# A change to a kernel

A Trainium2 kernel in Tile. Each change is traced through the code before it is run; then its result is given, and at the end why.

## The inputs

From the reference program:

~~~python
D_MODEL = 1024
BATCH = 1
SEQ = 512
DEPTH = 1
DEC_BATCH = 8
DEC_SEQ = 1
PAST_LEN = 2048
PAGE_SIZE = 128
RET_DK = 256
RET_HEADS = D_MODEL // RET_DK
RET_DV = 2 * RET_DK
RET_QK = RET_HEADS * RET_DK
RET_V = RET_HEADS * RET_DV
RET_CHUNK = 128
ROPE_BASE = 10000.0
ATT_GROUPS = ((128, 1), (512, 4), (2048, 16))
N_GROUPS = len(ATT_GROUPS)
ATT_HPG = 4
ATT_HD = 128
ATT_HEADS = N_GROUPS * ATT_HPG
ATT_W = ATT_HEADS * ATT_HD
ATT_OUT = ATT_HPG * ATT_HD
ATT_STREAM_WIN = 128
FFN_HIDDEN = -(-8 * D_MODEL // (3 * 256)) * 256
EPS = 1e-6
IN_WIDTHS = (RET_QK, RET_QK, RET_V, RET_V, ATT_W, ATT_W, ATT_W, D_MODEL, D_MODEL)
IN_TOTAL = sum(IN_WIDTHS)
IN_SPLIT_IDX = tuple(int(c) for c in np.cumsum(IN_WIDTHS)[:-1])
kernel_name = "retnet_longnet_gated_hybrid"
_drawn_inputs = setup_inputs
def setup_inputs(seed: int = 0) -> dict:
    key = jax.random.key(seed)
    ks = jax.random.split(key, 16)
    nrm = jax.random.normal
    f32 = jnp.float32
    return {
        "x_prompt": nrm(ks[0], (BATCH, SEQ, D_MODEL), f32),
        "x_sample": nrm(ks[1], (DEC_BATCH, DEC_SEQ, D_MODEL), f32),
        "state_ret": 0.1 * nrm(ks[2], (DEPTH, DEC_BATCH, RET_HEADS, RET_DK, RET_DV), f32),
        "cache_kv_w128": nrm(ks[3], (DEPTH, DEC_BATCH, min(ATT_GROUPS[0][0], PAST_LEN), 2, ATT_HPG, ATT_HD), f32),
        "cache_kv_w512": nrm(ks[4], (DEPTH, DEC_BATCH, min(ATT_GROUPS[1][0], PAST_LEN), 2, ATT_HPG, ATT_HD), f32),
        "cache_kv_w2048": nrm(ks[5], (DEPTH, DEC_BATCH, min(ATT_GROUPS[2][0], PAST_LEN), 2, ATT_HPG, ATT_HD), f32),
        "ln1_g": 1.0 + 0.02 * nrm(ks[6], (DEPTH, D_MODEL), f32),
        "w_in": nrm(ks[7], (DEPTH, D_MODEL, IN_TOTAL), f32) * D_MODEL ** -0.5,
        "ret_gn_g": 1.0 + 0.02 * nrm(ks[8], (DEPTH, RET_V), f32),
        "w_pa": nrm(ks[9], (DEPTH, RET_V, D_MODEL), f32) * RET_V ** -0.5,
        "w_pb": nrm(ks[10], (DEPTH, ATT_OUT, D_MODEL), f32) * ATT_OUT ** -0.5,
        "w_o": nrm(ks[11], (DEPTH, D_MODEL, D_MODEL), f32) * D_MODEL ** -0.5,
        "ln2_g": 1.0 + 0.02 * nrm(ks[12], (DEPTH, D_MODEL), f32),
        "w_ffn_in": nrm(ks[13], (DEPTH, D_MODEL, 2 * FFN_HIDDEN), f32) * D_MODEL ** -0.5,
        "w_ffn_out": nrm(ks[14], (DEPTH, FFN_HIDDEN, D_MODEL), f32) * FFN_HIDDEN ** -0.5,
        "lnf_g": 1.0 + 0.02 * nrm(ks[15], (D_MODEL,), f32),
    }
def setup_inputs(seed=0):
    import zlib
    import numpy as np
    out = dict(_drawn_inputs(seed))
    spreads = {}
    factors = {'ret_gn_g': 8.0,
     'ln2_g': 4.059,
     'lnf_g': 8.016,
     'cache_kv_w128': 4.132,
     'cache_kv_w512': 4.227,
     'cache_kv_w2048': 4.32}
    for name, (base, spread) in spreads.items():
        noise = np.random.default_rng([zlib.crc32(name.encode()), seed]).standard_normal(out[name].shape)
        drawn = base * np.exp(spread * noise) if base else spread * noise
        out[name] = __import__('jax').numpy.asarray(drawn.astype(out[name].dtype))
    for name, factor in factors.items():
        out[name] = (out[name] * factor).astype(out[name].dtype)
    return out
~~~

## The kernel

This version passes the check below. Parts that the changes do not touch are left out, as marked.

~~~python
from collections import deque
from contextlib import ExitStack
import concourse.bass as bass
import concourse.tile as tile
from concourse import mybir
from concourse._compat import with_exitstack
F32 = mybir.dt.float32
F32R = mybir.dt.float32r
AF = mybir.ActivationFunctionType
ALU = mybir.AluOpType
AX = mybir.AxisListType
PSUM = bass.MemoryType.PSUM
DRAM = bass.MemoryType.DRAM
EPS = 1e-6
T, NS, C, D = 512, 8, 520, 1024
HF, HT = 260, 256
RH, DK, DV = 4, 256, 512
AH, HD = 4, 128
DILS = (1, 4, 16)
NFF = 22
NSUB = 194
CHUNKS = ((0, 8), (8, 8), (16, 6))
LAST = [(c, k) for k0 in (0, 4) for c in range(2) for k in range(k0, min(k0 + 4, 6))]
LAST[8:] = [(0, 4), (1, 4), (0, 5), (1, 5)]
INQ = (6, 7, 9, 10, 11, 13, 14, 15, 17, 18, 19, 21)
FFSEQ = []
for (a_, n_), ahead_ in zip(CHUNKS, (1, 1, 0)):
    FFSEQ += [("in", i_, i_ in INQ) for i_ in range(a_ and a_ + 1, a_ + n_ + ahead_)]
    FFSEQ += [("out", c_, True) for c_ in range(0, 8, 2) if ahead_]
QUADS = {128 + 2 * i_: 4 for i_, e_ in enumerate(FFSEQ) if e_[2]}
GAMMA = [1.0 - 2.0 ** (-5.0 - h) for h in range(RH)]
@with_exitstack
def tile_hybrid_layer(
    ctx: ExitStack,
# ... lines 35 to 37 left out
):
# ... lines 39 to 42 left out
    V, A, G_, PE, SP = nc.vector, nc.scalar, nc.gpsimd, nc.tensor, nc.sync
    cpool = ctx.enter_context(tc.tile_pool(name="cpool", bufs=1))
    wpool = ctx.enter_context(tc.tile_pool(name="wpool", bufs=3))
    bpool = ctx.enter_context(tc.tile_pool(name="bpool", bufs=1))
    dpool = ctx.enter_context(tc.tile_pool(name="dpool", bufs=1, space=DRAM))
    pmain = ctx.enter_context(tc.tile_pool(name="pmain", bufs=2, space=PSUM))
    pside = ctx.enter_context(tc.tile_pool(name="pside", bufs=3, space=PSUM))
    ctx.enter_context(tc.manual_schedule())
    def open_pool(name, side):
        return tc.alloc_tile_pool(name=name, bufs=1, side=side, reuse_waits="tile")
    def halves(ap):
        return ap.rearrange("p (f c) -> p f c", f=2)
    def tokv(ap):
        return halves(ap)[:, :, :HT]
    def smpv(ap):
        return halves(ap)[:, :, HT:HF]
    def tcol(t):
        return t + (4 if t >= HT else 0)
    def f32(ap):
        return ap.bitcast(F32)
    rp = open_pool("rp", "right")
    vec = cpool.tile([128, 40], F32, name="vec")
    warm = cpool.tile([128, 1], F32, name="warm")
# ... lines 66 to 68 left out
    om = rp.tile([128, NS, 32], F32, name="om")
    G_.memset(om, 0.0)
    G_.memset(om.rearrange("p b m -> p (b m)")[:, ::33], 1.0)
    xa = rp.tile([128, 4, C], F32, tag="g", name="xa")
    xb = [rp.tile([128, C], F32, tag="st", bufs=8, name=f"xb{i}") for i in range(4)]
    xraw = [xa[:, k, :] for k in range(4)] + xb
    cst = cpool.tile([128, 276], F32, name="cst")
# ... lines 76 to 80 left out
    g1v, g2v, gfv, gnv = vec[:, 0:8], vec[:, 8:16], vec[:, 16:24], vec[:, 24:40]
    tracks = {"P": deque(), "S": deque(), "Q": deque()}
    pattern = ["P"]
    tick = [0]
    delayed = []
    def later(n, fn):
        delayed.append([n, fn])
    def run_delayed(all_=False):
        for e in list(delayed):
            e[0] -= 1
            if all_ or e[0] <= 0:
                delayed.remove(e)
                e[1]()
    def step(name):
        q = tracks[name]
        while q:
            try:
                next(q[0])
                return
            except StopIteration:
                q.popleft()
    def pump():
        run_delayed()
        for name in pattern[tick[0] % len(pattern)]:
            step(name)
        tick[0] += 1
    def drain(name=None, all_=True):
        for nm in (name,) if name else ("P", "S", "Q"):
            while tracks[nm]:
                run_delayed()
                step(nm)
        if not name:
            run_delayed(True)
    def push(name, gen):
        tracks[name].append(gen)
        return gen
    def finish(name, gen):
        while gen in tracks[name]:
            run_delayed()
            step(name)
    raw, split, qsum = {}, {}, {}
# ... lines 122 to 131 left out
    NRAW = 4
    AHEAD = 5
    def load_sub(s):
        if s < NSUB:
            raw[s] = wpool.tile([128, 1024], F32, tag="raw", bufs=NRAW, name=f"raw{s}")
            SP.dma_start(raw[s], wall[s])
    def left(b):
        kind, s, j = blocks[b]
        if kind == "p":
            return raw[s][:, 512 * j:512 * j + 512]
        w = 128 * QUADS[s]
        t, i = ((s, 1), ("q", 0), (s + 1, 0), (s + 1, 1), ("q", 1), ("q", 0), (s, 0))[j]
        return (qsum[s] if t == "q" else raw[t])[:, i * w:(i + 1) * w]
    def block_sum(b):
# ... lines 146 to 149 left out
        if j == 1:
            qsum[s] = home[0].tile([128, 1024], F32, tag="qq", name=f"qq{s}")
# ... lines 152 to 158 left out
    def block_tiles(b):
        w = 128 * QUADS[blocks[b][1]] if blocks[b][0] == "q" else 512
        split[b] = tuple(wpool.tile([128, 512], F32R, tag=t, bufs=6, name=f"{t}{b}")[:, :w] for t in ("wh", "wl"))
        return split[b]
# ... lines 163 to 166 left out
        def low():
            V.tensor_tensor(l, r, f32(h), op=ALU.subtract)
            kind, s, j = blocks[b]
            if kind == "p" and j == 1:
                load_sub(s + NRAW)
            elif kind == "q" and j == 6:
                load_sub(s + NRAW)
                load_sub(s + 1 + NRAW)
        later(2, low)
    def advance(t):
        while done["add"] < min(t + AHEAD + 2, len(blocks)):
            b = done["add"]
            done["add"] += 1
            block_sum(b)
        while done["hi"] < min(t + AHEAD + 1, len(blocks)):
            b = done["hi"]
            done["hi"] += 1
            block_hi(b)
    tr = rp.tile([128, 2, C], F32, name="tr")
    for s in range(2):
        raw[s] = wpool.tile([128, 1024], F32, tag="raw", bufs=NRAW, name=f"raw{s}")
# ... lines 188 to 202 left out
    def product(pm, n, k, nk, src, fs):
        h, l = split[bid[n // 8, n % 8 // 4]]
        j = n % 4
        wh, wl = h[:, j * 128:(j + 1) * 128], l[:, j * 128:(j + 1) * 128]
        xh, xl = src(k)
        for w, x, first, last in ((wh, xh, k == 0, False), (wh, xl, False, False), (wl, xh, False, k == nk - 1)):
            for f in fs:
                PE.matmul(pm[:, f, :HF], w, x[f] if isinstance(x, tuple) else x[:, f * HF:(f + 1) * HF], start=first, stop=last)
    def begin(n):
        if n % 4 == 0:
            advance(bid[n // 8, n % 8 // 4])
    turn = {"next": 0, "busy": 1}
    def bank_pair(i):
        while True:
            t = pmain.tile([128, 2, 512], F32, tag="pm", name="pm")
            turn["next"] ^= 1
            if turn["next"] != i:
                return t
    def free_pair():
        turn["busy"] ^= 1
        return bank_pair(turn["busy"])
    def unit(nk, src, evac=None):
        pm = free_pair()
        for k in range(nk):
            n = pos[0]
            pos[0] += 1
            begin(n)
            product(pm, n, k, nk, src, (0, 1))
            pump()
        if evac:
            evac(pm[:, :, :HF])
        return pm[:, :, :HF]
    SEVEN = ((0, 0), (1, 3), (0, 4), (2, 1), (0, 5), (1, 2), (0, 6))
# ... lines 236 to 241 left out
        for _ in range(2):
# ... lines 243 to 262 left out
    def sbank(name="sp"):
        return pside.tile([128, 512], F32, tag="s", name=name)
    def abank(name="acc"):
        return pside.tile([128, 512], F32, tag="acc", bufs=1, name=name)
    def pe_T(out, in_, n=128):
        PE.transpose(out, in_, ident[:n, :n])
    BL = 65
    def rstd_rows(pool, ssq, rows, ncol, n, tag):
        v = pool.tile([128, 8], F32, tag=tag + "v", bufs=2, name="v")
        V.tensor_scalar(v[:rows, :ncol], ssq, 1.0 / n, EPS, op0=ALU.mult, op1=ALU.add)
        r = pool.tile([128, 8], F32, tag=tag + "r", bufs=2, name="r")
        G_.tensor_tensor(r[:rows, :ncol], v[:rows, :ncol], mhalf[:rows].to_broadcast([rows, ncol]), op=ALU.pow)
        return r
    def bcast_cols(out, r, rows, ncol):
        for j in range(ncol):
            PE.matmul(out[:, j, :], r[:rows, j:j + 1].to_broadcast([rows, 128]), ident[:rows, :rows],
                      start=True, stop=True)
    X0 = bpool.tile([128, 16, C], F32R, tag="bg", name="X0")
    X = bpool.tile([128, 16, C], F32R, tag="bx", name="X")
    def tmp(name="t"):
        return rp.tile([128, C], F32, tag="t", bufs=6, name=name)
# ... lines 284 to 287 left out
    def x0_split(k):
        A.activation(X0[:, k, :], xraw[k], AF.Copy, scale=g1v[:, k:k + 1])
        V.scalar_tensor_tensor(X0[:, 8 + k, :], xraw[k], g1v[:, k:k + 1], f32(X0[:, k, :]), op0=ALU.mult,
                               op1=ALU.subtract)
# ... lines 292 to 294 left out
    def w_split(s, i):
        (h, l), r = split[2 * s + i], left(2 * s + i)
        A.activation(h, r, AF.Copy)
        V.tensor_tensor(l, r, f32(h), op=ALU.subtract)
# ... lines 299 to 309 left out
    rs1 = rp.tile([128, C], F32, tag="rs", name="rs1")
    sqa = rp.tile([128, 2, C], F32, tag="kth", name="sqa")
# ... lines 312 to 317 left out
        for _ in range(13):
# ... lines 319 to 328 left out
        for _ in range(9):
# ... lines 330 to 335 left out
        for _ in range(6):
# ... lines 337 to 343 left out
    def norm_rot(tens, which):
        for t, rv in ((tens[which], tokv(rs1)), (tens[which + "s"], smpv(rs1))):
            for i in range(2):
                G_.tensor_tensor(halves(t[:, i, :]), halves(t[:, i, :]), rv, op=ALU.mult)
    def gen_xnorm():
        def parts(k, xn):
            A.activation(X[:, k, :], xn, AF.Copy)
            later(2, lambda: V.tensor_tensor(X[:, 8 + k, :], xn, f32(X[:, k, :]), op=ALU.subtract))
# ... lines 352 to 362 left out
    def x0src(k):
        return X0[:, k, :], X0[:, 8 + k, :]
    def xsrc(k):
        return X[:, k, :], X[:, 8 + k, :]
    SCO = (0, 512, 896, 1152)
    scs = [rp.tile([128, 1408], F32R, name=f"sc{i}") for i in range(2)]
    for i in range(2):
        G_.memset(f32(scs[i][:, 1152:1280]), 0.0)
    vd = [dpool.tile([8, DV], F32, name=f"vd{h}") for h in range(RH)]
    before = None
    for h in range(RH):
        Dt = rp.tile([128, T], F32, tag="Dt", bufs=1, name="Dt")
        A.dma_start(Dt, dmat[:, h, :])
        tens = {}
        def rot(which):
            st = {}
            cosv, sinv = halves(tr[:, 0, :]), halves(tr[:, 1, :])
            def ev0(pm):
                a, b = tmp("ra"), tmp("rb")
                V.tensor_tensor(halves(a), pm, cosv, op=ALU.mult)
                V.tensor_tensor(halves(b), pm, sinv, op=ALU.mult)
                st["a"], st["b"] = a, b
            def ev1(pm):
                a, b = st["a"], st["b"]
                full = rp.tile([128, 2, T], F32, tag=which + "T", name=which + "T")
                smp = rp.tile([128, 2, NS], F32, tag=which + "s", bufs=2, name=which + "s")
# ... lines 389 to 391 left out
                V.tensor_tensor(halves(d), pm, cosv, op=ALU.mult)
                for i, (u, w, op) in enumerate(((a, c, ALU.subtract), (b, d, ALU.add))):
                    V.tensor_tensor(halves(full[:, i, :]), tokv(u), tokv(w), op=op)
                    V.tensor_tensor(halves(smp[:, i, :]), smpv(u), smpv(w), op=op)
                if which == "k":
                    V.tensor_scalar(smp, smp, DK ** -0.5, None, op0=ALU.mult)
                tens[which], tens[which + "s"] = full, smp
            return ev0, ev1
        def gen_scores(h, tens, Dt):
            kt = [rp.tile([128, 4, DK], F32R, tag="kt" + i, name="kt" + i) for i in "hl"]
# ... lines 402 to 404 left out
            for x, i in ((q, "h"), (k, "l")):
                p = rp.tile([128, 4, T], F32R, tag="v" + i, bufs=1, name="p" + i)
                hi, lo = p[:, 0:2, :], p[:, 2:4, :]
                A.activation(hi, x, AF.Copy)
                later(3, lambda x=x, hi=hi, lo=lo: V.tensor_tensor(lo, x, f32(hi), op=ALU.subtract))
                parts.append((hi, lo))
                yield
            (qh, ql), (kh, kl) = parts
            for _ in range(3 if h else 8):
                yield
            for jb in range(4):
                n = T - 128 * jb
# ... lines 417 to 419 left out
                for i, (dt, x, y) in enumerate(mm):
                    PE.matmul(sp[:, :T - i0], x[:, dt, jb * 128:(jb + 1) * 128], y[:, dt, i0:], start=i == 0,
                              stop=i == len(mm) - 1)
                yield
                sp = sp[:, jb * 128 - i0:]
                t = tmp("sc")
                o = SCO[jb] + (128 if jb == 3 else 0)
                hi, lo = scs[0][:, o:o + n], scs[1][:, o:o + n]
                V.tensor_tensor(t[:, :n], sp[:, :n], Dt[:, :n], op=ALU.mult)
                A.activation(hi, t[:, :n], AF.Copy)
                later(2, lambda hi=hi, lo=lo, t=t, n=n: V.tensor_tensor(lo, t[:, :n], f32(hi), op=ALU.subtract))
            tens["v"] = [rp.tile([128, 4, DV], F32R, tag="v" + i, bufs=1, name="v" + i) for i in "hl"]
            for jp in range(2):
# ... lines 433 to 442 left out
                for i in range(2):
                    jb = 2 * jp + i
                    V.scalar_tensor_tensor(kt[1][:, jb, :], sp[:, i * 256:(i + 1) * 256], kdec[:, h, jb:jb + 1],
                                           f32(kt[0][:, jb, :]), op0=ALU.mult, op1=ALU.subtract)
        def gen_vT(h, c, vT, tens):
            yield
            sp = sbank()
            for jb in range(4):
                pe_T(sp[:, jb * 128:(jb + 1) * 128], vT[:, tcol(128 * jb):tcol(128 * jb) + 128])
            yield
            spv = sp.rearrange("p (j c) -> p j c", j=4)
            hi, lo = (v[:, :, c * 128:(c + 1) * 128] for v in tens["v"])
            A.activation(hi, spv, AF.Copy)
            yield
            V.tensor_tensor(lo, spv, f32(hi), op=ALU.subtract)
        def gen_out(h, tens):
            v, kt = tens["v"], tens["kt"]
            three = ((0, 0), (0, 1), (1, 0))
            acc = rp.tile([128, T], F32, tag="rs", name="ssa")
            for c in range(4):
                sp = sbank()
                for jb in range(4):
                    i0 = min(jb * 128, HT)
                    for x, y in three:
                        PE.matmul(sp[:, i0:], v[x][:, jb, c * 128:(c + 1) * 128], scs[y][:, SCO[jb]:SCO[jb] + T - i0],
                                  start=jb == 0 and x == y, stop=jb == 3 and x == 1)
                    if jb == 0:
                        yield
                yield
                if c == 0:
                    A.activation(acc, sp, AF.Square)
                else:
                    sq = tmp("sq")
                    A.activation(sq[:, :T], sp, AF.Square)
                    later(2, lambda sq=sq: G_.tensor_tensor(acc, acc, sq[:, :T], op=ALU.add))
                V.scalar_tensor_tensor(tokv(GT[:, 4 * h + c, :]), halves(sp), gnv[:, 4 * h + c:4 * h + c + 1],
                                       tokv(tens["g"][:, c, :]), op0=ALU.mult, op1=ALU.mult)
            tens["gdone"] = True
            for dt in range(2):
                sp = sbank()
                for jb in range(4):
                    for x, y in three:
                        PE.matmul(sp, kt[x][:, jb, dt * 128:(dt + 1) * 128], v[y][:, jb, :], start=jb == 0 and x == y,
                                  stop=jb == 3 and x == 1)
                    if jb % 2:
                        yield
                sf = tmp("sf")
                A.activation(sf[:, :DV], sp, AF.Copy)
                yield
                later(2, lambda sf=sf, dt=dt: SP.dma_start(s_p[0, 0, h, dt * 128:(dt + 1) * 128, :], sf[:, :DV]))
            sp = sbank()
            for j in range(4):
                PE.matmul(sp[:, j:j + 1], acc[:, j * 128:(j + 1) * 128], ones1, start=True, stop=True)
            yield
            r = rstd_rows(rp, sp[:, :4], 128, 4, DV, "gn")
            for _ in range(4):
                yield
            rs = sbank("rs")
            bcast_cols(rs.rearrange("p (j c) -> p j c", c=128), r[:, :4], 128, 4)
            yield
            for c in range(4):
                o = tokv(GT[:, 4 * h + c, :])
                V.tensor_tensor(o, o, halves(rs), op=ALU.mult)
                if c % 2:
                    yield
        def gen_sample(h, tens):
# ... lines 509 to 516 left out
            def load_state(i):
                if i < 2 * NS:
                    sts[i] = rp.tile([128, DV], F32, tag="st", bufs=8, name="st")
                    SP.dma_start(sts[i], state[0, i // 2, h, i % 2 * 128:i % 2 * 128 + 128, :])
            def load_v(b):
                if b < NS:
                    vbs[b] = rp.tile([128, DV], F32, tag="vb", bufs=2, name="vb")
                    SP.dma_start(vbs[b], vd[h][b:b + 1, :].to_broadcast([128, DV]))
            kvs = {}
            def outer(i):
                if i < 2 * NS:
                    b, dt = divmod(i, 2)
                    kvs[i] = tmp("kv")
                    A.activation(kvs[i][:, :DV], vbs[b], AF.Copy, scale=ks[:, dt, b:b + 1])
            ys = {}
            def store(i):
                SP.dma_start(s_s[0, i // 2, h, i % 2 * 128:i % 2 * 128 + 128, :], sts[i])
                later(6, lambda: load_state(i + 8))
            def first(i):
                b = i // 2
                ys[b] = rp.tile([128, DV], F32, tag="y", bufs=4, name="y")
                A.activation(ys[b], sts[i], AF.Copy, scale=qs[:, 0, b:b + 1])
                later(2, lambda: store(i))
            def second(i):
                b = i // 2
                V.scalar_tensor_tensor(ys[b], sts[i], qs[:, 1, b:b + 1], ys[b], op0=ALU.mult, op1=ALU.add)
                later(2, lambda: store(i))
# ... lines 544 to 556 left out
            for i in range(2 * NS):
# ... lines 558 to 562 left out
                later(1, lambda i=i, f=second if dt else first: f(i))
                yield
                if i % 8 == 7:
                    for _ in range(3):
                        yield
                    for bb in range(b - 3, b + 1):
                        j = bb % 4
# ... lines 570 to 580 left out
            os_ = rp.tile([128, 2, 32], F32, tag="os", name="os")
# ... lines 582 to 587 left out
            ss = rp.tile([128, NS], F32, tag="ss", bufs=1, name="ss")
# ... lines 589 to 627 left out
        tens["vs"] = rp.tile([128, 4, NS], F32, tag="vs", bufs=2, name="vs")
        def v_units():
            for c in range(4):
                def ev_v(pm, c=c):
                    vT = tmp("vT")
                    if h == 0:
                        V.tensor_tensor(halves(vT), pm, halves(rs1), op=ALU.mult)
                        V.tensor_copy(halves(tens["vs"][:, c, :]), smpv(vT))
                    else:
                        A.activation(halves(vT), pm, AF.Copy)
                        V.tensor_copy(halves(tens["vs"][:, c, :]), pm[:, :, HT:HF])
                    push("P", gen_vT(h, c, vT, tens))
                unit(8, src, ev_v)
        def g_units():
            while h and not before["gdone"]:
                run_delayed()
                step("P")
            tens["g"] = rp.tile([128, 4, C], F32, tag="g", bufs=1, name="g")
            tens["gs"] = rp.tile([128, 4, NS], F32, tag="gs", bufs=2, name="gs")
            for c in range(4):
                def ev_g(pm, c=c, tens=tens):
                    g = tens["g"][:, c, :]
                    A.activation(halves(g), pm, AF.Silu)
                    later(1, lambda: V.tensor_copy(halves(tens["gs"][:, c, :]), smpv(g)))
                unit(8, xsrc, ev_g)
        def start_sample():
            if h:
                finish("S", gs)
            return push("S", gen_sample(h, tens))
        if h == 0:
            v_units()
            drain("S")
            GT = bpool.tile([128, 16, C], F32, tag="bg", name="GT")
            gs = start_sample()
            g_units()
        elif h < RH - 1:
            g_units()
            v_units()
            gs = start_sample()
        else:
            v_units()
            gs = start_sample()
            g_units()
        push("P", gen_out(h, tens))
        before = tens
        pattern[:] = ["PS", "P", "PS"] if h == RH - 2 else ["P", "S", "P", "PS", "P", "S"]
    SG = {}
    def open_gates(name, w, cs):
        pool = open_pool(name, "left")
        t = pool.tile([128, len(cs), C], F32, name=name + "t")
        for j, c in enumerate(cs):
            SG[w, c] = t[:, j, :]
        return pool
    def gate(c, w):
        def ev_gate(pm, s=SG[w, c]):
            A.activation(halves(s), pm, AF.Tanh, scale=0.5)
            later(1, lambda: V.tensor_scalar(s, s, 0.5, 0.5, op0=ALU.mult, op1=ALU.add))
        unit(8, xsrc, ev_gate)
    gpools = [open_gates("sga", 0, range(7))]
    pattern[:] = ["PS"]
    for c in range(7):
        gate(c, 0)
    drain()
    rp.release()
    gpools.append(open_gates("sgc", 0, (7,)))
    olp = open_pool("olp", "left")
    OT = olp.tile([128, 2, AH, C], F32R, name="OT")
    sT = olp.tile([128, 3, 3, 128], F32, name="sT")
    G_.memset(sT, 0.0)
    srow = olp.tile([128, 3, 2, 128], F32, name="srow")
    Ss = olp.tile([128, 3, 128], F32, name="Ss")
    G_.memset(Ss, 0.0)
    glp = open_pool("glp", "right")
    GA = glp.tile([128, 32, C], F32R, name="GA")
    def gen_gsplit():
        for k in range(16):
            A.activation(GA[:, 2 * k, :], GT[:, k, :], AF.Copy)
            later(1, lambda k=k: V.tensor_tensor(GA[:, 2 * k + 1, :], GT[:, k, :], f32(GA[:, 2 * k, :]), op=ALU.subtract))
            yield
    pattern[:] = ["P"]
# ... lines 708 to 710 left out
        def ev_a(pm, c=c):
            s = halves(SG[0, c])
            V.tensor_tensor(s, s, pm, op=ALU.mult)
# ... lines 714 to 717 left out
    amk = ap.tile([128, 512], F32, name="amk")
# ... lines 719 to 721 left out
    d0 = [dpool.tile([T, 2], F32, name=f"d0{h}") for h in range(AH)]
    cd = [dpool.tile([1, 3 * T], F32, name=f"cd{h}") for h in range(AH)]
    qd = [[dpool.tile([1, NS * HD], F32, name=f"qd{h}{g}") for g in range(3)] for h in range(AH)]
    area = bpool.tile([128, 16 * C], F32, tag="bg", name="area")
    def slot(i):
        return area[:, i * 1024:i * 1024 + 1024]
    swork = [(h, g) for h in range(AH) for g in range(3)]
    vwork = [(g, b) for g in range(3) for b in range(0, NS, 2)]
    VS = (6, 7, 0, 1, 2)
    def load_k(i):
        if i < len(swork):
            h, g = swork[i]
            src = caches[g][0, :, :, 0, h, :].rearrange("b (j d) e -> d j b e", d=DILS[g])[0]
            SP.dma_start(slot(i % 3).rearrange("p (b e) -> p b e", b=NS), src)
    def load_v(i):
        if i < len(vwork):
            g, b = vwork[i]
            src = caches[g][0, b:b + 2, :, 1, :, :].rearrange("b (j d) h e -> d j b (h e)", d=DILS[g])[0]
            SP.dma_start(slot(VS[i % 5]).rearrange("p (u c) -> p u c", u=2), src)
    load_k(0)
    load_k(1)
    def gen_sk(i):
# ... lines 744 to 749 left out
        qr = ap.tile([NS, HD], F32, tag="qr", bufs=2, name="qr")
# ... lines 751 to 756 left out
        for _ in range(8):
# ... lines 758 to 765 left out
    def gen_att(g, h, got, head):
        qT, kT, vT = got[0], got[1], got[2]
        vtok = ap.tile([128, 4, HD], F32, tag="vtok", bufs=2, name="vtok")
        ktok = ap.tile([128, 4, HD], F32, tag="ktok", bufs=2, name="ktok")
        stt = head["st0"] if g == 0 else head["st12"]
        o = 2 * (g - 1) if g else 0
        S = ap.tile([128, 4, 256 if g == 0 else 128], F32, tag=f"S{min(g, 1)}", bufs=1 if g == 0 else 2, name="S")
        ng = ap.tile([128, 4], F32, tag="ng", bufs=2, name="ng")
# ... lines 774 to 816 left out
        def kvout():
            for which, t in ((0, ktok), (1, vtok)):
                if g == 0:
                    SP.dma_start(kvps[g][0, 0, :, which, h, :], t[:, 3, :])
                else:
                    SP.dma_start(kvps[g][0, 0, :, which, h, :].rearrange("(i r) d -> i r d", r=4), t)
# ... lines 823 to 825 left out
        for i0 in range(0, len(parts), 4):
            sp = sbank()
            pt = ap.tile([128, 512], F32, tag="pt", bufs=3, name="pt")
# ... lines 829 to 843 left out
    def gen_combine(h, head, after):
        while after in tracks["P"]:
            yield
        st0, st12, O = head["st0"], head["st12"], head["O"]
        m0 = ap.tile([128, 4, 2], F32, tag="m0", name="m0")
# ... lines 849 to 851 left out
        for _ in range(10):
# ... lines 853 to 855 left out
        M = ap.tile([128, 4, 1], F32, tag="M", name="M")
        V.tensor_tensor(M, ms[0], ms[1], op=ALU.max)
        V.tensor_tensor(M, M, ms[2], op=ALU.max)
        E = ap.tile([128, 3, 4, 1], F32, tag="E", name="E")
# ... lines 860 to 863 left out
        W = ap.tile([128, 3, 4, 1], F32, tag="W", name="W")
# ... lines 865 to 872 left out
        cb = ap.tile([128, 3, T], F32, tag="cb", name="cb")
        SP.dma_start(cd[h].rearrange("o (g p r) -> p (o g) r", g=3, r=4), E.rearrange("p g r o -> p g (r o)"))
        SP.dma_start(cb.rearrange("p g t -> p (g t)"), cd[h].to_broadcast([128, 3 * T]))
        for _ in range(14):
            yield
        def mod4(t):
            return t.rearrange("p (i r) -> p r i", r=4)
        def res(t):
            return t.rearrange("p (r i) -> p r i", r=4)
# ... lines 882 to 895 left out
    def gen_srow(g):
        sp = sbank()
        for i in range(2):
            pe_T(sp[:, i * 128:(i + 1) * 128], sT[:, g, 1 + i, :])
        yield
        A.activation(srow[:, g].rearrange("p i c -> p (i c)"), sp[:, :256], AF.Copy)
        def out():
            for h in range(AH):
                SP.dma_start(kvss[g][0, :, 0, :, h, :], srow[32 * h:32 * h + 8, g])
        later(3, out)
        yield
    pattern[:] = ["PSQ"]
    for h in range(AH):
        head = {"st0": ap.tile([128, 4, 2], F32, tag="st0", bufs=2, name="st0"),
                "st12": ap.tile([128, 4, 4], F32, tag="st12", bufs=2, name="st12"),
                "O": ap.tile([128, 3, T], F32, tag="O", bufs=2, name="O")}
        for g in range(3):
            got = {}
            def ev(pm, i, scale, g=g, h=h, got=got):
                t = ap.tile([128, T], F32, tag="qkv"[i] + "T", bufs=2, name="qkv"[i] + "T")
                if g == 0:
                    A.activation(halves(t), pm[:, :, :HT], AF.Copy, scale=scale)
                else:
                    A.activation(t.rearrange("p (r f i) -> p r f i", r=4, f=2),
                                 pm[:, :, :HT].rearrange("p f (i r) -> p r f i", r=4), AF.Copy, scale=scale)
                V.tensor_scalar(sT[:, g, i, 32 * h:32 * h + 8].rearrange("p (f c) -> p f c", f=2), pm[:, :, HT:HF], scale,
                                None, op0=ALU.mult)
                got[i] = t
# ... lines 924 to 934 left out
    def gen_satt(sa):
# ... lines 936 to 939 left out
        ps = sa.tile([128, 3, 128], F32, name="ps")
        for g in range(3):
            V.tensor_tensor(ps[:, g, :], sT[:, g, 0, :], sT[:, g, 1, :], op=ALU.mult)
        for _ in range(2):
# ... lines 944 to 950 left out
        mx = sa.tile([128, 4], F32, name="mx")
        V.tensor_reduce(mx[:, 0:1], sp[:, :387], AX.X, ALU.max, negate=True)
        Pr = sa.tile([128, 388], F32, name="Pr")
# ... lines 954 to 956 left out
        for _ in range(6):
# ... lines 958 to 965 left out
        for _ in range(3):
# ... lines 967 to 998 left out
    M = bpool.tile([128, 16, C], F32R, tag="bg", name="M")
    for c in range(8):
        def ev_b(pm, c=c):
            s = halves(SG[1, c])
            V.tensor_tensor(s, s, pm, op=ALU.mult)
            G_.tensor_tensor(SG[0, c], SG[0, c], SG[1, c], op=ALU.add)
            later(3, lambda: A.activation(M[:, c, :], SG[0, c], AF.Copy))
            later(6, lambda: V.tensor_tensor(M[:, 8 + c, :], SG[0, c], f32(M[:, c, :]), op=ALU.subtract))
# ... lines 1007 to 1012 left out
    hT = hp.tile([128, 8, C], F32, name="hT")
    rs2 = hp.tile([128, C], F32, name="rs2")
    fp = open_pool("fp", "right")
    home.append(fp)
    X2 = bpool.tile([128, 16, C], F32R, tag="bx", name="X2")
    acc2 = fp.tile([128, C], F32, name="acc2")
    xres = {}
    def ftmp(name):
        return fp.tile([128, C], F32, tag="t", bufs=5, name=name)
    def load_x(c):
        if c < 8:
            xres[c] = ftmp("xr")
            SP.dma_start(xres[c], xT[:, c, :])
    load_x(0)
    load_x(1)
    for c in range(8):
        def ev_o(pm, c=c):
# ... lines 1030 to 1032 left out
            V.tensor_scalar(x2, h, g2v[:, c:c + 1], None, op0=ALU.mult)
            A.activation(X2[:, c, :], x2, AF.Copy)
            later(2, lambda: V.tensor_tensor(X2[:, 8 + c, :], x2, f32(X2[:, c, :]), op=ALU.subtract))
            if c == 0:
                A.activation(acc2, h, AF.Square)
            else:
                sq = ftmp("sq2")
                A.activation(sq, h, AF.Square)
                later(3, lambda: V.tensor_tensor(acc2, acc2, sq, op=ALU.add))
# ... lines 1042 to 1044 left out
    def gen_norm2():
        for _ in range(8):
            yield
        sp = sbank()
        for j in range(8):
            PE.matmul(sp[:BL, j:j + 1], acc2[:, BL * j:BL * j + BL], ones1, start=True, stop=True)
        yield
        r = rstd_rows(fp, sp[:BL, :8], BL, 8, D, "n2")
        yield
        yield
        yield
        for f in range(2):
            sp = sbank()
            bcast_cols(sp[:, :HF].rearrange("p (j c) -> p j c", c=BL), r[:, 4 * f:4 * f + 4], BL, 4)
            V.tensor_copy(rs2[:, f * HF:(f + 1) * HF], sp[:, :HF])
            yield
        normed.append(1)
    pattern[:] = ["P"]
    XP = bpool.tile([128, 2, 4, 4, HF], F32R, tag="bg", name="XP")
    XT = fp.tile([128, 2, 4, 4, HF], F32R, name="XT")
    def gen_factors():
        yield from gen_norm2()
        xs = {}
        def one(c, out):
            x = ftmp("xn")
            V.scalar_tensor_tensor(x, hT[:, c, :], g2v[:, c:c + 1], rs2, op0=ALU.mult, op1=ALU.mult)
            xs[c] = x
            hi, lo = (XP[:, i, c // 2, 1:3, :] if c % 2 else XP[:, i, c // 2, 0::3, :] for i in range(2))
            A.activation(hi, halves(x), AF.Copy)
            later(2, lambda: V.tensor_tensor(lo, halves(x), f32(hi), op=ALU.subtract))
        for c in range(8):
            one(c, None)
            yield
            yield
        for k in range(4):
            x1, x2 = xs.get(2 * k), xs.get(2 * k + 1)
            if k < 3:
                x1, x2 = ftmp("xn"), ftmp("xn")
                for c, x in ((2 * k, x1), (2 * k + 1, x2)):
                    V.scalar_tensor_tensor(x, hT[:, c, :], g2v[:, c:c + 1], rs2, op0=ALU.mult, op1=ALU.mult)
                yield
            t = fp.tile([128, 4, HF], F32, tag="ts", name="ts")
            V.tensor_tensor(t[:, 0, :], x1[:, :HF], x1[:, HF:], op=ALU.subtract)
            V.scalar_tensor_tensor(t[:, 1, :], x2[:, HF:], -1.0, t[:, 0, :], op0=ALU.mult, op1=ALU.subtract)
            V.tensor_tensor(t[:, 2, :], x2[:, HF:], x1[:, HF:], op=ALU.subtract)
            V.scalar_tensor_tensor(t[:, 3, :], t[:, 1, :], -1.0, x2[:, :HF], op0=ALU.mult, op1=ALU.subtract)
            yield
            for j in (0, 2):
                hi, lo = XT[:, 0, k, j:j + 2, :], XT[:, 1, k, j:j + 2, :]
                A.activation(hi, t[:, j:j + 2, :], AF.Copy)
                yield
                V.tensor_tensor(lo, t[:, j:j + 2, :], f32(hi), op=ALU.subtract)
                yield
    def xnsrc(k):
        return tuple((XP[:, i, k // 2, k % 2, :], XP[:, i, k // 2, 2 if k % 2 else 3, :]) for i in range(2))
    def xfactor(i, k, x):
        return XP[:, i, k, x, :] if x < 3 else XT[:, i, k, x - 3, :]
    def ufactor(i, k, x):
        return (UL4 if i else UH4)[:, k, x, :]
    pattern[:] = ["PS"]
    push("P", gen_factors())
    UL = fp.tile([128, 28, HF], F32R, name="UL")
    UF = fp.tile([128, 8, HF], F32, name="UF")
    NP = CHUNKS[2][0]
    NX = 3
    def snaps():
        return [fp.tile([128, 2, HF], F32, tag=t, bufs=b, name=t) for t, b in (("s12", 2), ("s35", 1))]
    def whole(i, t):
        hi, lo = (halves(u[:, i - NP, :]) for u in (UHp, ULp))
        A.activation(hi, t, AF.Copy)
        later(2, lambda: V.tensor_tensor(lo, t, f32(hi), op=ALU.subtract))
    def middle(i, mult):
        if i > NP:
            t = halves(ftmp("fu"))
            mult(t)
            whole(i, t)
            return
        if i == NX - 1:
            rights.append(push("S", right(UF, 0)))
        if i % 2 == 0 and rights:
            finish("S", rights[-1])
        mult(UF[:, 1:3, :] if i % 2 else UF[:, 0::7, :])
        if i % 2 and i > 1:
            rights.append(push("S", right(UF, i % 8 // 2)))
    rights = []
    def right(t, k):
        yield
        V.tensor_tensor(t[:, 3, :], t[:, 0, :], t[:, 7, :], op=ALU.subtract)
        V.scalar_tensor_tensor(t[:, 4, :], t[:, 2, :], -1.0, t[:, 3, :], op0=ALU.mult, op1=ALU.subtract)
        yield
        V.tensor_tensor(t[:, 5, :], t[:, 2, :], t[:, 7, :], op=ALU.subtract)
        V.scalar_tensor_tensor(t[:, 6, :], t[:, 4, :], -1.0, t[:, 1, :], op0=ALU.mult, op1=ALU.subtract)
        yield
        for j, n in ((0, 3), (3, 2), (5, 2)):
            hi, lo = (u[:, k, j:j + n, :] for u in (UH4, UL4))
            A.activation(hi, t[:, j:j + n, :], AF.Copy)
            yield
            yield
            V.tensor_tensor(lo, t[:, j:j + n, :], f32(hi), op=ALU.subtract)
            yield
    def open_u():
        nonlocal UH4, UL4, UHp, ULp
        UH = bpool.tile([128, 28, HF], F32R, tag="bx", name="UH")
        UH4, UL4 = (u.rearrange("p (k x) c -> p k x c", x=7) for u in (UH, UL))
        UHp, ULp = (u.rearrange("p (k f) c -> p k (f c)", f=2) for u in (UH, UL))
    UH4 = UL4 = UHp = ULp = None
    def ffn_in(i):
        s = {}
        def ev_fa(pm, s=s):
            t = ftmp("fa")
            if i < NX:
                V.tensor_tensor(halves(t), pm, halves(rs2), op=ALU.mult)
                A.activation(t, t, AF.Silu)
            else:
                A.activation(halves(t), pm, AF.Silu)
            s["a"] = t
        def ev_fb(pm, i=i, s=s):
            if i < NX:
                t = ftmp("fb")
                V.tensor_tensor(halves(t), pm, halves(rs2), op=ALU.mult)
                pm = halves(t)
            if i == NX - 1:
                open_u()
            middle(i, lambda out: V.tensor_tensor(out, pm, halves(s["a"]), op=ALU.mult))
        src = (lambda k: (X2[:, k, :], X2[:, 8 + k, :])) if i < NX else xnsrc
        pa = unit(8, src, ev_fa if i else None)
        pb = unit(8, src, ev_fb if i else None)
        if i == 0:
            while not normed:
# ... lines 1174 to 1177 left out
    def ffn_in_quad(i):
        s12, s35 = snaps()
        t = ftmp("fa")
        def evac(j, bank):
            if j in (3, 5):
                f = (j - 3) // 2
                V.tensor_tensor(t[:, f * HF:(f + 1) * HF], bank, s12[:, f, :], op=ALU.add)
                if f:
                    A.activation(t, t, AF.Silu)
            elif j == 4:
                later(1, lambda: V.tensor_tensor(s35[:, 0, :], s35[:, 0, :], s35[:, 1, :], op=ALU.add))
            elif j == 6:
                def mult(out):
                    for f, x in ((0, bank), (1, s35[:, 0, :])):
                        V.scalar_tensor_tensor(out[:, f, :], x, -1.0, t[:, f * HF:(f + 1) * HF], op0=ALU.mult, op1=ALU.mult)
                middle(i, mult)
        quad(xfactor, [s12[:, 0, :], s12[:, 1, :], s35[:, 0, :], s35[:, 1, :]], evac)
    def ffn_out(c):
        s12, s35 = snaps()
        h1, h2 = halves(hT[:, c, :]), halves(hT[:, c + 1, :])
        def evac(j, bank):
            if j == 3:
                V.tensor_tensor(h1[:, 0, :], bank, h1[:, 0, :], op=ALU.add)
                later(1, lambda: V.tensor_tensor(h1, h1, s12, op=ALU.add))
            elif j == 4:
                later(1, lambda: V.tensor_tensor(s35[:, 0, :], s35[:, 0, :], s35[:, 1, :], op=ALU.add))
            elif j == 5:
                V.tensor_tensor(h1[:, 1, :], bank, h1[:, 1, :], op=ALU.add)
                V.tensor_tensor(h2[:, 1, :], h2[:, 1, :], s35[:, 0, :], op=ALU.subtract)
            elif j == 6:
                V.tensor_tensor(h2[:, 0, :], h2[:, 0, :], bank, op=ALU.subtract)
        quad(ufactor, [s12[:, 0, :], s12[:, 1, :], s35[:, 0, :], s35[:, 1, :]], evac)
    for kind, i, seven in FFSEQ:
        if kind == "out":
            if i == 0:
                finish("S", rights[-1])
            ffn_out(i)
            continue
        if i == NP + 1:
            whole(NP, UF[:, 0::7, :])
        (ffn_in_quad if seven else ffn_in)(i)
    last = bpool.tile([128, 7 * D], F32, tag="bg", name="last")
    yt = last[:, :4 * D].rearrange("p (j c) -> p j c", j=4)
# ... lines 1221 to 1223 left out
    def fin_T(c, f):
        h = hT[:, c, :]
        sp, sp2 = sbank(), sbank()
        for j in range(2):
            o = f * HF + 128 * j
            pe_T(sp[:, j * 128:(j + 1) * 128], h[:, o:o + 128])
        pe_T(sp2[:4, :128], h[:, f * HF + HT:(f + 1) * HF])
        return sp, sp2
    def fin_ss(f, sq, first):
        for j in range(2):
            PE.matmul(ssb[:, 2 * f + j:2 * f + j + 1], sq[:, 128 * j:128 * j + 128], ones1, start=first and f + j == 0,
                      stop=not first, skip_group_check=True)
        PE.matmul(ssb[:4, 4 + f:5 + f], sq[:, HT:HF], ones1, start=False, stop=not first, skip_group_check=True)
    def fin_g(c, f, sp, sp2):
        cs = slice(c * 128, (c + 1) * 128)
        V.tensor_tensor(yt[:, 2 * f:2 * f + 2, cs], sp[:, :256].rearrange("p (j c) -> p j c", j=2),
                        gb[:, cs][:, None, :].to_broadcast([128, 2, 128]), op=ALU.mult)
        V.tensor_tensor(ys[:, f, cs], sp2[:4, :128], gb[:4, cs], op=ALU.mult)
    def fin_sum(c, fs):
        o = slice(HF * fs[0], HF * fs[-1] + HF)
        if c == 0:
            A.activation(ssa[:, o], hT[:, c, o], AF.Square)
        else:
            sq = ftmp("sqf")[:, :HF * len(fs)]
            A.activation(sq, hT[:, c, o], AF.Square)
            later(2, lambda: V.tensor_tensor(ssa[:, o], ssa[:, o], sq, op=ALU.add))
    def gen_final(c, fs=(0, 1)):
        for f in fs:
            a = fin_T(c, f)
            yield
            fin_g(c, f, *a)
            yield
    def finals(c, fs=(0, 1)):
        fin_sum(c, fs)
        later(2, lambda: push("P", gen_final(c, fs)))
# ... lines 1259 to 1277 left out
    def usrc(k):
        return UHp[:, k, :], ULp[:, k, :]
    def ev_f(pm, c, f=None):
        fs = slice(None) if f is None else slice(f, f + 1)
        h = halves(hT[:, c, :])[:, fs]
        V.tensor_tensor(h, pm, h, op=ALU.add)
# ... lines 1284 to 1298 left out
        unit(nk, usrc, lambda pm, c=c: ev_f(pm, c))
# ... lines 1300 to 1326 left out
_OUTS = [(1, 512, 1024), (8, 1, 1024), (1, 1, 4, 256, 512), (1, 8, 4, 256, 512),
# ... lines 1328 to 1354 left out
def _tiles(w):
    k, n = w.shape
    return w.reshape(k // 128, 128, n // 128, 128).transpose(2, 0, 1, 3)
# ... lines 1358 to 1373 left out
    def quad(w1, w2):
        w = np.stack([w1, w2]).reshape(2, 4, 2, 128, 128)
        return [w[1, :, 1], w[0, :, 0], w[1, :, 0], w[0, :, 1]]
# ... lines 1377 to 1389 left out
    xp, xs = f["x_prompt"][0], f["x_sample"][:, 0]
# ... lines 1391 to 1398 left out
def kernel(**inputs):
    import numpy as np
    import concourse.bacc as bacc
    from concourse.bass_utils import run_bass_kernel_spmd
    arrays = _layout(np, inputs)
    nc = bacc.Bacc("TRN2", target_bir_lowering=False, num_devices=1, dynamic_dma_scratch_size=1024)
    args = [nc.dram_tensor(n, a.shape, mybir.dt.from_np(a.dtype), kind="ExternalInput").ap() for n, a in arrays.items()]
    args += [nc.dram_tensor(f"out{i}", s, F32, kind="ExternalOutput").ap() for i, s in enumerate(_OUTS)]
    with tile.TileContext(nc) as tc:
        tile_hybrid_layer(tc, *args)
    r = run_bass_kernel_spmd(nc, [arrays], core_ids=[0])
    return tuple(r.results[0][f"out{i}"] for i in range(len(_OUTS)))
~~~

## The check

Each version is built for the chip and then run in the instruction-level simulator with its race detector on. The run must end, and the outputs must be finite and agree with the reference within bounds. A version can fail by a data race, a semaphore race, a deadlock, NaN or inf, wrong values, a read of memory that it has not written, or a refusal by the build. The simulator fills memory that was never written with NaN and refuses most reads of bytes that still belong to an earlier tile. Tile gives a tile its slot at its first write; tiles of one tag take their slots in the order in which the code first writes them, while other ready work may be reordered; a deadlock over slots is found when the kernel is built.

## Change 1, to the kernel above

~~~diff
--- before.py
+++ after.py
@@ -22,12 +22,13 @@
 CHUNKS = ((0, 8), (8, 8), (16, 6))
 LAST = [(c, k) for k0 in (0, 4) for c in range(2) for k in range(k0, min(k0 + 4, 6))]
 LAST[8:] = [(0, 4), (1, 4), (0, 5), (1, 5)]
-INQ = (6, 7, 9, 10, 11, 13, 14, 15, 17, 18, 19, 21)
+INQ = (7, 8, 9, 11, 12, 13, 15, 16, 17, 19, 20, 21)
 FFSEQ = []
 for (a_, n_), ahead_ in zip(CHUNKS, (1, 1, 0)):
     FFSEQ += [("in", i_, i_ in INQ) for i_ in range(a_ and a_ + 1, a_ + n_ + ahead_)]
     FFSEQ += [("out", c_, True) for c_ in range(0, 8, 2) if ahead_]
 QUADS = {128 + 2 * i_: 4 for i_, e_ in enumerate(FFSEQ) if e_[2]}
+SCW = (8, 7, 7, 6)
 GAMMA = [1.0 - 2.0 ** (-5.0 - h) for h in range(RH)]
 @with_exitstack
 def tile_hybrid_layer(
@@ -410,7 +411,7 @@
                 parts.append((hi, lo))
                 yield
             (qh, ql), (kh, kl) = parts
-            for _ in range(3 if h else 8):
+            for _ in range(SCW[h]):
                 yield
             for jb in range(4):
                 n = T - 128 * jb
@@ -479,6 +480,7 @@
                                        tokv(tens["g"][:, c, :]), op0=ALU.mult, op1=ALU.mult)
             tens["gdone"] = True
             for dt in range(2):
+                yield
                 sp = sbank()
                 for jb in range(4):
                     for x, y in three:
@@ -563,7 +565,7 @@
                 later(1, lambda i=i, f=second if dt else first: f(i))
                 yield
                 if i % 8 == 7:
-                    for _ in range(3):
+                    for _ in range(5):
                         yield
                     for bb in range(b - 3, b + 1):
                         j = bb % 4
@@ -670,7 +672,7 @@
             g_units()
         push("P", gen_out(h, tens))
         before = tens
-        pattern[:] = ["PS", "P", "PS"] if h == RH - 2 else ["P", "S", "P", "PS", "P", "S"]
+        pattern[:] = ["PS", "PS", "P", "PS"] if h == RH - 2 else ["P", "S", "P", "PS", "P", "S"]
     SG = {}
     def open_gates(name, w, cs):
         pool = open_pool(name, "left")
@@ -1064,34 +1066,33 @@
     XT = fp.tile([128, 2, 4, 4, HF], F32R, name="XT")
     def gen_factors():
         yield from gen_norm2()
-        xs = {}
-        def one(c, out):
+        def one(c):
             x = ftmp("xn")
             V.scalar_tensor_tensor(x, hT[:, c, :], g2v[:, c:c + 1], rs2, op0=ALU.mult, op1=ALU.mult)
-            xs[c] = x
             hi, lo = (XP[:, i, c // 2, 1:3, :] if c % 2 else XP[:, i, c // 2, 0::3, :] for i in range(2))
             A.activation(hi, halves(x), AF.Copy)
             later(2, lambda: V.tensor_tensor(lo, halves(x), f32(hi), op=ALU.subtract))
         for c in range(8):
-            one(c, None)
-            yield
-            yield
+            one(c)
+            for _ in range(4):
+                yield
         for k in range(4):
-            x1, x2 = xs.get(2 * k), xs.get(2 * k + 1)
-            if k < 3:
-                x1, x2 = ftmp("xn"), ftmp("xn")
-                for c, x in ((2 * k, x1), (2 * k + 1, x2)):
-                    V.scalar_tensor_tensor(x, hT[:, c, :], g2v[:, c:c + 1], rs2, op0=ALU.mult, op1=ALU.mult)
+            x1, x2 = ftmp("xn"), ftmp("xn")
+            for c, x in ((2 * k, x1), (2 * k + 1, x2)):
+                V.scalar_tensor_tensor(x, hT[:, c, :], g2v[:, c:c + 1], rs2, op0=ALU.mult, op1=ALU.mult)
                 yield
             t = fp.tile([128, 4, HF], F32, tag="ts", name="ts")
             V.tensor_tensor(t[:, 0, :], x1[:, :HF], x1[:, HF:], op=ALU.subtract)
             V.scalar_tensor_tensor(t[:, 1, :], x2[:, HF:], -1.0, t[:, 0, :], op0=ALU.mult, op1=ALU.subtract)
+            yield
             V.tensor_tensor(t[:, 2, :], x2[:, HF:], x1[:, HF:], op=ALU.subtract)
             V.scalar_tensor_tensor(t[:, 3, :], t[:, 1, :], -1.0, x2[:, :HF], op0=ALU.mult, op1=ALU.subtract)
+            yield
             yield
             for j in (0, 2):
                 hi, lo = XT[:, 0, k, j:j + 2, :], XT[:, 1, k, j:j + 2, :]
                 A.activation(hi, t[:, j:j + 2, :], AF.Copy)
+                yield
                 yield
                 V.tensor_tensor(lo, t[:, j:j + 2, :], f32(hi), op=ALU.subtract)
                 yield
@@ -1104,11 +1105,11 @@
     pattern[:] = ["PS"]
     push("P", gen_factors())
     UL = fp.tile([128, 28, HF], F32R, name="UL")
-    UF = fp.tile([128, 8, HF], F32, name="UF")
+    UF = {}
     NP = CHUNKS[2][0]
     NX = 3
     def snaps():
-        return [fp.tile([128, 2, HF], F32, tag=t, bufs=b, name=t) for t, b in (("s12", 2), ("s35", 1))]
+        return [fp.tile([128, 2, HF], F32, tag=t, bufs=b, name=t) for t, b in (("s12", 1), ("s35", 1))]
     def whole(i, t):
         hi, lo = (halves(u[:, i - NP, :]) for u in (UHp, ULp))
         A.activation(hi, t, AF.Copy)
@@ -1119,29 +1120,37 @@
             mult(t)
             whole(i, t)
             return
+        if i % 2 == 0:
+            if len(rights) > 1:
+                finish("S", rights[-2])
+            UF[i // 2] = fp.tile([128, 4, HF], F32, tag="uf", bufs=2, name="uf")
+        t = UF[i // 2]
+        mult(t[:, 1:3, :] if i % 2 else t[:, 0::3, :])
         if i == NX - 1:
-            rights.append(push("S", right(UF, 0)))
-        if i % 2 == 0 and rights:
-            finish("S", rights[-1])
-        mult(UF[:, 1:3, :] if i % 2 else UF[:, 0::7, :])
-        if i % 2 and i > 1:
-            rights.append(push("S", right(UF, i % 8 // 2)))
+            rights.append(push("S", right(UF[0], 0)))
+        if i % 2 and i > NX - 1:
+            rights.append(push("S", right(t, i % 8 // 2)))
     rights = []
-    def right(t, k):
-        yield
-        V.tensor_tensor(t[:, 3, :], t[:, 0, :], t[:, 7, :], op=ALU.subtract)
-        V.scalar_tensor_tensor(t[:, 4, :], t[:, 2, :], -1.0, t[:, 3, :], op0=ALU.mult, op1=ALU.subtract)
-        yield
-        V.tensor_tensor(t[:, 5, :], t[:, 2, :], t[:, 7, :], op=ALU.subtract)
-        V.scalar_tensor_tensor(t[:, 6, :], t[:, 4, :], -1.0, t[:, 1, :], op0=ALU.mult, op1=ALU.subtract)
-        yield
-        for j, n in ((0, 3), (3, 2), (5, 2)):
+    def right(b, k):
+        yield
+        t = fp.tile([128, 4, HF], F32, tag="us", name="us")
+        V.tensor_tensor(t[:, 0, :], b[:, 0, :], b[:, 3, :], op=ALU.subtract)
+        yield
+        V.scalar_tensor_tensor(t[:, 1, :], b[:, 2, :], -1.0, t[:, 0, :], op0=ALU.mult, op1=ALU.subtract)
+        yield
+        V.tensor_tensor(t[:, 2, :], b[:, 2, :], b[:, 3, :], op=ALU.subtract)
+        yield
+        V.scalar_tensor_tensor(t[:, 3, :], t[:, 1, :], -1.0, b[:, 1, :], op0=ALU.mult, op1=ALU.subtract)
+        yield
+        for x, j, n in ((b[:, 0:3], 0, 3), (t[:, 0:2], 3, 2), (t[:, 2:4], 5, 2)):
             hi, lo = (u[:, k, j:j + n, :] for u in (UH4, UL4))
-            A.activation(hi, t[:, j:j + n, :], AF.Copy)
-            yield
-            yield
-            V.tensor_tensor(lo, t[:, j:j + n, :], f32(hi), op=ALU.subtract)
-            yield
+            A.activation(hi, x, AF.Copy)
+            yield
+            if k < 3:
+                yield
+            V.tensor_tensor(lo, x, f32(hi), op=ALU.subtract)
+            if k < 3:
+                yield
     def open_u():
         nonlocal UH4, UL4, UHp, ULp
         UH = bpool.tile([128, 28, HF], F32R, tag="bx", name="UH")
@@ -1214,7 +1223,7 @@
             ffn_out(i)
             continue
         if i == NP + 1:
-            whole(NP, UF[:, 0::7, :])
+            whole(NP, UF[NP // 2][:, 0::3, :])
         (ffn_in_quad if seven else ffn_in)(i)
     last = bpool.tile([128, 7 * D], F32, tag="bg", name="last")
     yt = last[:, :4 * D].rearrange("p (j c) -> p j c", j=4)
~~~

### Trace

1. The hunks in order.
 - `INQ` becomes (7,8,9,11,12,13,15,16,17,19,20,21), and `QUADS` follows. `SCW` is new.
 - `gen_scores` waits `SCW[h]` steps.
 - `gen_out` yields before each state product (PSUM tag `s`).
 - `gen_sample` waits 5 instead of 3. The pattern for the last head changes.
 - `gen_factors` drops `xs`, adds yields, and recomputes x1 and x2 for every k (tags `t`, `ts`; tiles XP, XT).
 - `UF` becomes a dict of [128,4,260] tiles (tag `uf`, 2 slots). `s12` drops to 1 slot.
 - `middle` and `right` are rewritten, with new tag `us`. `whole(NP, ...)` reads `UF[8][:, 0::3, :]`.

2. `INQ`. The count is 12 before and after. `FFSEQ` has 9+4+8+4+5 = 30 entries, so its subs are 128..187, and `NSUB` = 194 leaves 6 for the tail. Every entry keeps two subs, so keys stay even and distinct. In `low`, a pair loads s+4 and s+5 at j == 6, and a plain sub loads s+4 at j == 1. Loads stay in ascending order over the 4 `raw` slots. Runs of three quads already existed (9,10,11). `quad`, `block_sum` and `_layout` are partly left out; the printed constants all derive from `QUADS`.

3. `SCW`. Is Dt (1 slot) rewritten for head h+1 before `gen_scores(h)` has emitted its reads? Heads 1 and 2 have 96 pumps with 4 P steps in 6, so 64 steps. `gen_out(h-1)` takes 8+8+8 = 24 steps with the new yields. `gen_scores` takes about 2+7+4 plus a few unseen, near 18. It ends near step 42 to 46. The four `gen_vT` add 12. Dt and qT/kT are read well before the next head writes them.

4. Last head: can `vT` tiles fill the six `t` slots? About 3 steps of transposes remain, then 24 of `gen_out(2)`, so 27 of the first 32 pumps at one P step each. Scores then run near pumps 33 to 50. vT0 appears at 40, vT1 at 48. The `sc` tiles live about three pumps each near 41 to 47. Peak is vT0 plus three `sc` plus the sample track's `kv`. The old wait of 3 put the `sc` tiles at 38 to 44, over the same vT0. The new wait adds no tile to that peak. `gen_sample` is partly left out, so the `kv` lead is not fixed exactly.

5. `gen_out`. The new `yield` stands before `sp = sbank()`, when no bank is held. The `sf` DMA binds `sf` and `dt` as defaults. `acc` gets its last add at later(2), several steps before the `ones1` matmuls.

6. `gen_sample(3)` starts before `g_units`. Does the faster S pattern reach `gs` too soon? 32 pumps at 3 of 4 give 24 S steps. Sixteen iterations plus two waits of 5 need at least 26 steps before `os_`. The last copy into `gs` comes one pump after the last g unit. The longer wait covers the faster pattern. Other two-slot sample tiles are protected by `finish("S", gs)`.

7. XP. Input pair 3 is the first reader through `xnsrc`, after 3*16 = 48 pumps. `gen_norm2` uses calls 1 to 14, and call 15 appends `normed` and runs `one(0)`. `one(c)` is at call 15+4c, so `one(7)` is call 43, and its low half comes at pump 45. Pump 49's product reads k = 0 first. Three pumps of margin remain in code order, and each write precedes its reader.

8. XT. Each k takes 2+1+2+6 = 11 calls, from call 47 to call 90. The first quad is i = 7, after 112 pumps. All of XT is emitted first. `ts` has one slot; its last read is the final subtract of k, ahead of the next k's first write. Its contents are x10-x11, -x21-t0, x21-x11, -t1-x20, unchanged. In tag `t`, the long-lived xs[6] and xs[7] are gone, so pressure falls: x1, x2, one `fa` and one transient `fb` fit in five.

9. `hT` is read up to call 81. `ffn_out(0)` first changes `hT` after pair 8, past pump 90. Recomputing x1 and x2 reads the same values as `one`.

10. `right` algebra. The old indices 0,1,2,7 are now b[0..3]. Even i writes `0::3` (0 and 3), odd i writes `1:3`. t0 = b0-b3, t1 = -b2-t0, t2 = b2-b3, t3 = -t1-b1. These go to UH4 rows 3,4,5,6, and b[0:3] to rows 0,1,2. Shapes are [128,3,260] and [128,2,260] on both sides. All operands are SBUF F32, with F32R written by ScalarE or VectorE as before.

11. `uf` slots.
 - i=0 and 1 fill UF[0]. i=2 writes UF[1], then pushes right(UF[0],0). `open_u` ran just before, and X2's last product is already emitted.
 - i=3 pushes UF[1] with k=1. i=4 has two rights, so `finish("S", rights[-2])` completes UF[0] before UF[2] takes its slot.
 - i=6 completes k=1. i=8 completes k=2 before UF[4].
 - `ffn_out(0)` finishes rights[-1], k=3, so all four UH4 rows are written.
 - i=9 pushes right(UF[4],0) after the outs have read UH. i=16 completes UF[6] before UF[8], and the outs finish UF[7].
 - i=17 reads `UF[8][:, 0::3, :]`, written by i=16, now a quad, through `out[:, f, :]` for f=0,1. Nothing takes a `uf` slot later.

12. `us`, one slot: the S track steps only `q[0]`, so one `right` runs at a time and its last read precedes the next tile. For k=3 fewer yields alter spacing only; Tile still orders the ScalarE write before VectorE's read.

13. `s12` with one slot. Its last read is at j=5 in an input quad. In `ffn_out` it is one pump after j=3. The next quad writes a snapshot only after its own first product. `s35` already lives on one slot, with its last read at j=6 or j=5. No printed read of `s12` falls behind the next quad's snapshot, though `quad` itself is partly left out.

14. Space, in bytes per partition.
 - wpool: 16384+24576 = 40960. bpool: 2*33280 = 66560. hT and rs2: 18720.
 - fp: acc2 2080, t 10400, XT 33280, ts 4160, UL 29120, uf 8320, us 4160, s12 2080, s35 2080, qq 4096, n2 tiles 128, together 99904 (97824 before).
 - Sum 226144, plus vec 160, warm 32 and cst 1120 = 227456.
 - The SBUF page of the Trainium skill gives 224 KiB active, 229376. Less the 1024 scratch set in `kernel` that is about 228,200, leaving about 740. Growth is 2080. Tiles in left-out lines could eat this, but the printed ones fit.

15. Weighing. No printed access precedes its writer or outlives its slot. The riskiest new access is the third `uf` tile taking UF[0]'s slot, closed by `finish("S", rights[-2])`. The residual doubt is the margin of about 740 bytes, then the unseen `quad` timing with one `s12` slot. The forecast is that the version passes.

Verdict before the run: it passes the check (chance of passing: 82 in 100).

### Result

The version passed the check.

## Why change 1 passed

A near version deadlocked:

~~~text
DeadlockException: Deadlock detected!
Tile raw140_11491 (needed by I-11492, InstDMACopy from kernel.py::138) is waiting for a slot of tag 'raw' of pool 'wpool' (bufs=4); all of that tag's slots are held by raw136_11206, raw137_11276, raw138_11346, raw139_11416.
Tile fb_11466 (needed by I-11467, InstTensorTensor from kernel.py::1178) is waiting for a slot of tag 't' of pool 'fp' (bufs=5); all of that tag's slots are held by fa_11395, xn_11386, xn_11424, xn_11456, xn_11457.
[cut]
~~~

From that version to this one:

~~~diff
--- before.py
+++ after.py
@@ -1067,23 +1067,18 @@
     def gen_factors():
         yield from gen_norm2()
-        xs = {}
-        def one(c, out):
+        def one(c):
             x = ftmp("xn")
             V.scalar_tensor_tensor(x, hT[:, c, :], g2v[:, c:c + 1], rs2, op0=ALU.mult, op1=ALU.mult)
-            xs[c] = x
             hi, lo = (XP[:, i, c // 2, 1:3, :] if c % 2 else XP[:, i, c // 2, 0::3, :] for i in range(2))
             A.activation(hi, halves(x), AF.Copy)
             later(2, lambda: V.tensor_tensor(lo, halves(x), f32(hi), op=ALU.subtract))
         for c in range(8):
-            one(c, None)
+            one(c)
             for _ in range(4):
                 yield
         for k in range(4):
-            x1, x2 = xs.get(2 * k), xs.get(2 * k + 1)
-            if k < 3:
-                x1, x2 = ftmp("xn"), ftmp("xn")
-                for c, x in ((2 * k, x1), (2 * k + 1, x2)):
-                    V.scalar_tensor_tensor(x, hT[:, c, :], g2v[:, c:c + 1], rs2, op0=ALU.mult, op1=ALU.mult)
-                yield
+            x1, x2 = ftmp("xn"), ftmp("xn")
+            for c, x in ((2 * k, x1), (2 * k + 1, x2)):
+                V.scalar_tensor_tensor(x, hT[:, c, :], g2v[:, c:c + 1], rs2, op0=ALU.mult, op1=ALU.mult)
                 yield
             t = fp.tile([128, 4, HF], F32, tag="ts", name="ts")
~~~

The tightest place is tag `t` of pool `fp`, with `bufs=5`. `begin` and `product` come before each `pump()`, and every pump steps `gen_factors` once, so `one(c)` falls on call 15+4c. `one(6)` is call 39, `one(7)` call 43, and k=0 starts at call 47. Pair 2 covers pumps 33 to 48. Its `fa` is taken after pump 40 and its `fb` after pump 48, while the `ts` arithmetic that reads x1 and x2 starts at call 49.

In the near version `xs[c] = x` kept `xs[6]` and `xs[7]` for k=3. At `fb` the holders were xs[6], `fa`, xs[7], x1 and x2. The message lists `fa_11395`, `xn_11386`, `xn_11424`, `xn_11456`, `xn_11457`, and these ids follow that code order. `fa` is freed only by the multiply that needs `fb`, and the readers of the four `xn` tiles are emitted later on VectorE. The `raw140` wait is likely a consequence; the message is cut.

This version recomputes both tiles for every k with `x1, x2 = ftmp("xn"), ftmp("xn")`. At `fb` the tag holds x1, x2, `fa` and `fb`: four of five.

The kernel before the change also kept xs[6] and xs[7]. Its faster pace protected it: x1 and x2 were written at call 31 and last read at call 32, before pair 1's `fb`. The rule comes from the code and the message.

The trace in hindsight. The forecast was right. Step 8 decided it: "the long-lived xs[6] and xs[7] are gone", and x1, x2, `fa` and `fb` fit in five slots, which is the count the near version exceeded. It did not place `fb` between calls 47 and 49, where the pressure peaks. Recounting gives the same 24 steps of `gen_out`, 11 calls per k and 99904 bytes for the printed tiles of `fp`, with a margin of about 740 bytes before the tiles in left-out lines. Steps 4, 6 and 13 leaned on the partly left-out `gen_sample` and `quad`. The pass settles for the build and simulator that the left-out tiles fit, that one `s12` slot suffices, and that no `t` deadlock arises for the last head. Behaviour on the chip was not run.

To carry over. When yields are added to a generator that shares a slot tag with the main loop, recount at each main-loop allocation every tile whose last reader is emitted later, including tiles kept in a dictionary for a later trip.
